# A change to a kernel

A Trainium2 kernel in raw Bass. Each change is traced through the code before it is run; then its result is given, and at the end why.

## The inputs

From the reference program:

~~~python
D_MODEL = 1024
BATCH = 1
SEQ = 256
DEPTH = 4
DEC_BATCH = 8
DEC_SEQ = 1
PAST_LEN = 1024
PAGE_SIZE = 128
N_MIXERS = 3
N_LAYERS_NSA = (DEPTH + 2) // 3
N_LAYERS_HGRN = (DEPTH + 1) // 3
N_LAYERS_SSD = DEPTH // 3
ADA_CHUNKS = 6
NORM_EPS = 1e-6
D_FF = 4 * D_MODEL
NSA_HEADS = 16
NSA_HEAD_DIM = D_MODEL // NSA_HEADS
NSA_KV_HEADS = 4
NSA_GROUP = NSA_HEADS // NSA_KV_HEADS
CMP_STRIDE = 16
CMP_LEN = 2 * CMP_STRIDE
CMP_HIDDEN = 2 * NSA_HEAD_DIM
SEL_BLOCK = 64
SEL_TOP_N = 16
WINDOW = 512
WIN_Q_BLOCK = 128
SEL_Q_BLOCK = 16
NSA_Q_W = NSA_HEADS * NSA_HEAD_DIM
NSA_KV_W = NSA_KV_HEADS * NSA_HEAD_DIM
NSA_IN_W = NSA_Q_W + 6 * NSA_KV_W + 3 * NSA_HEADS
REL_BUCKETS = 32
REL_MAX_DIST = 128
HG_EXPAND = 128
HG_HEADS = D_MODEL // HG_EXPAND
HG_DK = HG_EXPAND
HG_DV = D_MODEL // HG_HEADS
HG_CHUNK = 64
HG_IN_W = 2 * HG_HEADS * HG_DK + 2 * HG_HEADS * HG_DV
SSD_D_INNER = 2 * D_MODEL
SSD_HEAD_DIM = 64
SSD_HEADS = SSD_D_INNER // SSD_HEAD_DIM
SSD_GROUPS = 8
~~~

The reference program's inputs, by name, type and shape:

~~~text
x_prompt: float32 [1, 256, 1024]
x_sample: float32 [8, 1, 1024]
cache_nsa_kv: float32 [2, 80, 128, 4, 4, 64]
cache_nsa_win: float32 [2, 8, 512, 2, 4, 64]
state_hgrn: float32 [1, 8, 8, 128, 128]
state_ssd: float32 [1, 8, 32, 64, 128]
state_ssd_conv: float32 [1, 8, 3, 4096]
page_table: int32 [8, 8]
c_prompt: float32 [1, 1024]
c_sample: float32 [8, 1024]
rel_bias: float32 [32, 16]
hgrn_lower_bounds: float32 [4, 1024]
w_ada: float32 [4, 1024, 6144]
b_ada: float32 [4, 6144]
norm_gains: float32 [4, 4, 1024]
w_mlp_in: float32 [4, 1024, 4096]
w_mlp_out: float32 [4, 4096, 1024]
nsa_w_in: float32 [2, 1024, 2608]
nsa_cmp_pos: float32 [2, 2, 32, 64]
nsa_cmp_w1: float32 [2, 2, 2048, 128]
nsa_cmp_w2: float32 [2, 2, 128, 64]
nsa_w_out: float32 [2, 1024, 1024]
hg_w_in: float32 [1, 1024, 4096]
hg_norm: float32 [1, 128]
hg_w_out: float32 [1, 1024, 1024]
ssd_w_in: float32 [1, 1024, 6176]
ssd_conv_w: float32 [1, 4, 4096]
ssd_conv_b: float32 [1, 4096]
ssd_dt_bias: float32 [1, 32]
ssd_a_log: float32 [1, 32]
ssd_d: float32 [1, 32]
ssd_norm: float32 [1, 2048]
ssd_w_out: float32 [1, 2048, 1024]
~~~

## The kernel

This version passes the check below. Parts that the changes do not touch are left out, as marked.

~~~python
import math
from contextlib import ExitStack
import numpy as np
import concourse.bass as bass
from concourse import mybir
F32 = mybir.dt.float32
I32 = mybir.dt.int32
ALU = mybir.AluOpType
ACT = mybir.ActivationFunctionType
AX = mybir.AxisListType
D = 1024
DT = D // 128
SEQ = 256
NB = 8
T = SEQ + NB
# ... lines 16 to 25 left out
HEADS = 16
KV = 4
HD = 64
GRP = HEADS // KV
CMP = 16
# ... lines 31 to 43 left out
ZT = SSD_I // 128
# ... lines 45 to 57 left out
def _constants():
    p = np.arange(128)
    wide, at = [], {}
    def put(name, a):
        a = np.asarray(a, np.float32).reshape(128, -1)
        at[name] = (sum(x.shape[1] for x in wide), a.shape[1])
# ... lines 64 to 76 left out
    put("group_sum", s // GRP == t // GRP)
# ... lines 78 to 97 left out
        self.sem, self.base, self.given = sem, 0, 0
    def at(self, k):
        return self.base + k
    def on(self, instruction, by=1, times=1):
# ... lines 102 to 111 left out
def bc(ap, axis, n):
    ap = ap.unsqueeze(axis)
    shape = list(ap.shape)
    shape[axis] = n
    return ap.broadcast_to(shape)
def hybrid_trunk(nc, a, outs, consts, stop=None):
    (y_p, y_s, kv_p, kv_s, win_p, win_s, hg_p, hg_s, ssd_p, ssd_s, conv_p, conv_s) = outs
    ctx = ExitStack()
    with ctx:
# ... lines 121 to 144 left out
        PS = ctx.enter_context(nc.psum_tensor("PS", [128, 8, 512], F32))
        def con(name, rows=128):
            o, n = WIDE_AT[name]
            return wide[0:rows, o:o + n]
        ident = con("ident")
        class Place:
            def __init__(self, start=0):
                self.at = start
            def __call__(self, *shape, rows=128):
                n = int(np.prod(shape))
                v = arena[0:rows, self.at:self.at + n]
# ... lines 156 to 179 left out
        stored = signal("stored")
# ... lines 181 to 275 left out
        def stage_prepare():
            P = Place()
            xtok = P(3, D)
            ctok = P(D, rows=C)
            rows = P(6, 128)
            nar = arena[0:32, P.at:P.at + NARROW.shape[1]]
            P.at += NARROW.shape[1]
            relb = P(HEADS, rows=32)
            bd = P(512, rows=HEADS)
# ... lines 285 to 300 left out
            with nc.Block() as block:
                @block.sync
                def _(sp):
                    for dst, src in [(wide[:, :], consts[0]), (nar, consts[1]),
# ... lines 305 to 308 left out
                        loaded.on(sp.dma_start(dst, src), 16)
                    for src, i, r, n in tables:
                        loaded.on(sp.dma_start(rows[r:r + n, i, :], src), 16)
# ... lines 312 to 322 left out
                    stored.on(sp.dma_start(bias_dram[:, 0:nb], mats.rearrange("p a b c -> p (a b c)")), 16)
                    stored.on(sp.dma_start(bias_dram[:, nb:], bcmp.rearrange("p a b c -> p (a b c)")), 16)
                    sp.wait_ge(stored.sem, stored.at(32))
                @block.vector
                def _(v):
# ... lines 328 to 344 left out
                    for i in range(2):
                        src = PS[:, 5, i * 240:(i + 1) * 240].rearrange("p (n h) -> p h n", h=HEADS)
                        step(nc.vector.tensor_tensor(bcmp[:, i], src, bc(cadd[:, i], 1, HEADS), ALU.add))
                    for n in range(8):
                        v.wait_ge(aux_ready.sem, aux_ready.at(3 + n))
                        src = PS[:, 4 + n % 4, :].rearrange("p (h t) -> p h t", h=4)
                        dst = mats[:, n // 4, 4 * (n % 4):4 * (n % 4) + 4, :]
                        if n < 4:
                            ins = nc.vector.tensor_tensor(dst, src, bc(con("causal_add"), 1, 4), ALU.add)
                        else:
                            ins = nc.vector.tensor_copy(dst, src)
# ... lines 356 to 363 left out
                    step(nc.vector.tensor_tensor(lbe, lbs, bc(lbt[:, 0], 1, DEPTH), ALU.subtract))
# ... lines 365 to 371 left out
                    step(nc.vector.tensor_tensor(lbe, lbe, bc(lbt[:, 1], 1, DEPTH), ALU.mult))
# ... lines 373 to 385 left out
                def _(pe):
                    pe.wait_ge(loaded.sem, loaded.at(16 * 19))
                    for n, (i, r, o) in enumerate(spans):
                        if n >= 4:
                            pe.wait_ge(mm_taken.sem, mm_taken.at(n - 3))
                        mm_ready.on(nc.tensor.transpose(PS[:, n % 4, 0:r], rows[0:r, i, :], ident[0:r, 0:r]))
# ... lines 392 to 430 left out
        def ada_bias(l, bank, i, first, turn):
            dst = mod[:, l % 2, bass.ds(i * turn + first, 4), :]
            bias = par[:, bass.ds(i * turn + (128 + l * 48 + first), 4)]
            src = PS[:, bank, 0:128].rearrange("p (m c) -> p m c", c=32)[:, :, 0:C]
            return nc.vector.tensor_tensor(dst, src, bc(bias, 2, C), ALU.add)
# ... lines 436 to 464 left out
        def take_m(s, t, ps):
            s.m_squared.on(nc.scalar.activation(sq[:, t, :], ps, ACT.Square))
            s.m_moved.on(nc.scalar.activation(mT[:, t, :], ps, ACT.Copy))
# ... lines 468 to 485 left out
        def post_dve(v, s, l, which, moved=None):
# ... lines 487 to 489 left out
            step(nc.vector.tensor_tensor(coef_post[:, :, :], md[:, part * DT:(part + 1) * DT, :],
                                         bc(gain(l, which), 2, C), ALU.mult))
# ... lines 492 to 496 left out
            def scale(p):
                m = mT[:, 2 * p:2 * p + 2, :]
                dve_step.on(nc.vector.tensor_tensor(m, m, bc(rstd[:, :], 1, 2), ALU.mult))
# ... lines 500 to 507 left out
        def pre_dve(v, s, l, which, after_post, early=None):
# ... lines 509 to 513 left out
            step(nc.vector.tensor_tensor(coef_pre[:, :, :], coef_pre[:, :, :], bc(gain(l, which), 2, C), ALU.mult))
# ... lines 515 to 521 left out
            def scale(p):
                s.x_scaled.on(nc.vector.tensor_tensor(hT[:, 2 * p:2 * p + 2, 0:SEQ], xT[:, 2 * p:2 * p + 2, 0:SEQ],
                                                      bc(rstd[:, 0:SEQ], 1, 2), ALU.mult))
            scale(0)
            step(nc.vector.tensor_tensor(samples, samples, bc(rstd[:, SEQ:T], 1, DT), ALU.mult))
# ... lines 527 to 554 left out
        def mlp_parts(l, h, s):
# ... lines 556 to 567 left out
            left, right = slice(0, HALF), slice(HALF, T)
# ... lines 569 to 690 left out
            def act_part(act):
                step = stepper(act, act_step)
                for n in range(8):
# ... lines 694 to 696 left out
                    mlp_copied.on(nc.scalar.activation(m1, both(0), ACT.Copy))
# ... lines 698 to 702 left out
                for i in range(2):
                    n = 11 + 4 * i
                    act.wait_ge(mlp_product.sem, product_done(n, 1))
                    mlp_copied.on(nc.scalar.activation(n1, both(0), ACT.Copy))
                    for tiles, columns, done in ((slice(2, 4), slice(0, T), 6), (slice(0, 2), left, 7), (slice(0, 2), right, 8)):
                        act.wait_ge(mlp_sums.sem, mlp_sums.at(56 + 8 * i + done))
                        t = slice(4 * i + tiles.start, 4 * i + tiles.stop)
# ... lines 710 to 730 left out
            def dve_part(v):
# ... lines 732 to 746 left out
                def add(dst, x, y):
                    mlp_sums.on(nc.vector.tensor_tensor(dst, x, y, ALU.add))
# ... lines 749 to 825 left out
        def output_parts(s):
# ... lines 827 to 846 left out
            def sp_part(sp):
                sp.wait_ge(mm_taken.sem, mm_taken.at(6))
                stored.on(sp.dma_start(y_p[0].rearrange("(i p) n -> p i n", p=128), ytok[:, 0:2, :]), 16)
                stored.on(sp.dma_start(y_s[:, 0, :], ytok[0:NB, 2, :]), 16)
                sp.wait_ge(stored.sem, stored.at(32))
# ... lines 852 to 885 left out
        def page_numbers(sp, at, engine=mybir.EngineType.SP):
# ... lines 887 to 893 left out
        def pages(sp, L, items, engine=mybir.EngineType.SP):
            for n in range(0, len(items), 4):
                numbers = page_numbers(sp, [b * PAGES + j for b, j, r, dst, sig in items[n:n + 4]], engine)
                for number, (b, j, r, dst, sig) in zip(numbers, items[n:n + 4]):
                    page = cache_pages[bass.ds(number + L * N_PHYS, 1), :, r, :].rearrange("g t n -> (g t) n")
                    sig.on(sp.dma_start(dst, page), 16)
# ... lines 900 to 910 left out
        def nsa_places():
# ... lines 912 to 916 left out
            p["qpad"] = P(NB, 2, 32)
            p["vnew"] = P(2 * KV * HD, rows=NB)
            p["pos"] = P(2)
            p["sample_end"] = P.at
            p["qT"] = P(2, GRP, T)
            p["kT_sel"] = P(2, T)
            p["kT_win"] = P(2, T)
            p["kc_p"] = P(2, N_CMP_P)
# ... lines 925 to 930 stand in the diff
                ins = nc.tensor.matmul(PS[32 * x:32 * x + NB, bank, 0:128], hT[:, k, SEQ:T],
                                       w[:, k, x * 128:(x + 1) * 128], start=k == 0, stop=k == 7)
            return ins
        cmp_weighted = signal("cmp_weighted")
        pos_terms = [rstd[:, 128 * r:128 * r + 128] for r in range(2)]
        def nsa_in_parts(l, h):
            L = l // 3
            p = nsa_places()
# ... lines 939 to 944 left out
            kv = p["kv"]
            def sp_part(sp):
# ... lines 947 to 957 left out
                stored.on(sp.dma_start(kv_p[L, 0].rearrange("(i p) r k d -> p i (r k d)", p=128),
                                       kv[:, 0:2, 0:1024]), 16)
                stored.on(sp.dma_start(kv_s[L, :, 0].rearrange("b r k d -> b (r k d)"), kv[0:NB, 2, 0:1024]), 16)
                stored.on(sp.dma_start(win_p[L, 0].rearrange("(i p) r k d -> p i (r k d)", p=128),
                                       kv[:, 0:2, 1024:1536]), 16)
                stored.on(sp.dma_start(win_s[L, :, WIN - 1].rearrange("b r k d -> b (r k d)"),
                                       kv[0:NB, 2, 1024:1536]), 16)
            def pe_part(pe):
# ... lines 966 to 992 left out
                for j, c0 in enumerate((512, 640, 1024, 1152)):
                    b = j % 4
                    for m in range(3):
                        r = 128 if m < 2 else NB
                        ins = nc.tensor.transpose(PS[:, b, m * 128:m * 128 + r], kv[0:r, m, c0:c0 + 128],
                                                  ident[0:r, 0:r])
                    pt_ready.on(ins)
            def act_part(act):
                for n in range(np_):
                    act.wait_ge(plan[n][0].sem, plan[n][1])
                    if n < 8:
                        half = 64 * (n // 2 % 2)
                        for e in range(2):
                            ins = nc.scalar.activation(p["qT"][half:half + 64, n // 4, 2 * (n % 2) + e, :],
                                                       PS[64 * e:64 * e + 64, n % 4, 0:T], ACT.Copy,
                                                       scale=HD ** -0.5)
                    else:
                        u, m = divmod(n - 8, 3)
                        if m < 2:
                            ins = nc.scalar.activation(kv[:, m, u * UC:(u + 1) * UC], PS[:, n % 4, :], ACT.Copy)
                        else:
                            for x in range(4):
                                ins = nc.scalar.activation(kv[0:NB, 2, u * UC + 128 * x:u * UC + 128 * x + 128],
                                                           PS[32 * x:32 * x + NB, n % 4, 0:128], ACT.Copy)
# ... lines 1017 to 1021 left out
            def dve_part(v):
# ... lines 1023 to 1027 left out
                    weight_position(v, mT_flat[:, 0:2048].rearrange("p (j e) -> p j e", j=16), L, 0, j, cmp_weighted.at(j))
                v.wait_ge(in_taken.sem, in_taken.at(8))
                for par2 in range(2):
                    for at in range(2):
                        for h in range(2):
                            rows = slice(64 * h, 64 * h + 64)
                            dst = p["qpad"][rows, par2::2, at, par2 * 16 + 8 * at + 4 * h:par2 * 16 + 8 * at + 4 * h + 4]
                            src = p["qT"][rows, at, :, SEQ + par2:T:2].rearrange("p g b -> p b g")
# ... lines 1036 to 1043 stand in the diff
            st["used"] += 5
            return sp_part, pe_part, act_part, dve_part
        bias_near, bias_far = signal("bias_near"), signal("bias_far")
        nb = 2 * HEADS * 128
        bias_mats = bias_dram[:, 0:nb].rearrange("p (i h n) -> p i h n", i=2, h=HEADS)
        bias_cmp = bias_dram[:, nb:].rearrange("p (i h n) -> p i h n", i=2, h=HEADS)
        def prompt_bias(p):
            kv = p["kv"]
            near = kv[:, 0:2, 0:GRP * 128].rearrange("p i (g n) -> p i g n", g=GRP)
            bcmp = kv[:, 2, 0:2 * HEADS * N_CMP_P].rearrange("p (i h n) -> p i h n", i=2, h=HEADS)
# ... lines 1054 to 1062 left out
        def stage_nsa_compress(l):
# ... lines 1064 to 1072 left out
            rows = lambda g: 128 if g < 4 else SEQ // CMP
            fc = [0, 256, 256, 512, 288]
            def compressed(act, n):
# ... lines 1076 to 1078 left out
                if r == 0:
                    src = PS[:, b, 0:256].rearrange("p (a n) -> p a n", a=2)
                    if g < 4:
                        ins = nc.scalar.activation(
                            p["kc_s"][:, :, 2 * g:2 * g + 2, 0:N_CMP_S],
                            src[:, :, 0:126].rearrange("p a (b n) -> p a b n", b=2), ACT.Copy)
                    else:
                        ins = nc.scalar.activation(p["kc_p"], src[:, :, 0:N_CMP_P], ACT.Copy)
                elif g < 4:
                    ins = nc.scalar.activation(p["vc_s"][0:63, 2 * g:2 * g + 2, :],
                                               PS[0:63, b, :].rearrange("p (b n) -> p b n", b=2), ACT.Copy)
                else:
                    ins = nc.scalar.activation(p["vc_p"][0:N_CMP_P, :], PS[0:N_CMP_P, b, 0:256], ACT.Copy)
                out_taken.on(ins)
            def regroup(i, h, t):
                n, x = divmod(i, 8)
                jj, b = divmod(x, 2)
                R = rows(order[n][0])
                src = PS[64 * h:64 * h + 64, 4 + i % 4, t * 256:(t + 1) * 256]
                if R == 128:
                    src = src.rearrange("p (a c u q) -> p u a q c", a=2, c=8, u=2)
                    for u in range(2):
                        dst = xt[64 * t:64 * t + 64, jj + 4 * u, :].rearrange("p (a k b q c) -> p a k b q c", a=2, k=2,
                                                                               b=2, c=8)
                        yield dst[:, :, h, b], src[:, u]
                else:
                    dst = xt[64 * t:64 * t + 64, jj + 4 * b, :].rearrange("p (a k n) -> p a k n", a=2, k=2)[:, :, h]
                    yield dst[:, :, 0:R], src.rearrange("p (a n) -> p a n", a=2)[:, :, 0:R]
            with nc.Block() as block:
                @block.sync
                def _(sp):
                    loaded.on(sp.dma_start(w1[1], a["nsa_cmp_w1"][L, 1].rearrange("(j p) e -> p j e", p=128)), 16)
                    chunk_pages(sp, L, 1, G)
                    sp.wait_ge(stored.sem, stored.at(0))
                    near, bcmp = prompt_bias(p)
                    bias_near.on(sp.dma_start(near, bias_mats[:, :, 0:GRP, :]), 16)
# ... lines 1115 to 1127 left out
                def _(pe):
# ... lines 1129 to 1131 left out
                    def turn(n, j):
                        i = 8 * n + j
                        g, r = order[n]
                        R = rows(g)
# ... lines 1136 to 1203 left out
                def _(v):
# ... lines 1205 to 1208 left out
                    for i in range(8 * len(order)):
                        v.wait_ge(pt_ready.sem, pt_ready.at(i + 1))
                        for t in range(2):
                            for dst, src in regroup(i, 0, t):
                                ins = nc.vector.tensor_copy(dst, src)
# ... lines 1214 to 1221 left out
                @block.scalar
                def _(act):
                    def regroups(i0, i1):
                        for i in range(i0, min(i1, 8 * len(order))):
                            act.wait_ge(pt_ready.sem, pt_ready.at(i + 1))
                            for t in range(2):
                                for dst, src in regroup(i, 1, t):
# ... lines 1229 to 1238 stand in the diff
                            act.wait_ge(aux_taken.sem, aux_taken.at(n + 1))
                        act.wait_ge(mm_ready.sem, mm_ready.at(n + 1))
                        given.on(nc.scalar.activation(hid[:, 0:m], PS[:, n % 2, 0:m], ACT.Gelu_apprx_tanh,
                                                      bias=p["pos"][:, r:r + 1]))
                    compressed(act, len(order) - 1)
            end_stage()
        def sample_places(l):
# ... lines 1246 to 1249 left out
            d["S"] = P(1602)
# ... lines 1251 to 1272 left out
        def stage_nsa_prompt(l):
            L = l // 3
            d = sample_places(l)
            p = nsa_places()
            P = p["rest"]
            kv, gates = p["kv"], p["gates"]
            near, bcmp = prompt_bias(p)
            later = P(2, HEADS - GRP, 128)
            S = P(3, GRP, 2, 256)
# ... lines 1282 to 1288 stand in the diff
            with nc.Block() as block:
                @block.sync
                def _(sp):
                    bias_far.on(sp.dma_start(later, bias_mats[:, :, GRP:, :]), 16)
                    o0 = NARROW_AT["past"][0]
                    loaded2.on(sp.dma_start(d["oh"], consts[1][:, o0:o0 + 1090]), 16)
                    loaded2.on(sp.dma_start(d["relb16"], a["rel_bias"]), 16)
                    for x in range(2):
                        for c in range(4):
                            src = a["cache_nsa_win"][L, 2 * c + x, :, 0].rearrange("(i p) k d -> p i (k d)", p=128)
                            k_loaded[x].on(sp.dma_start(d["K"][x][:, c], src), 16)
                @block.tensor
                def _(pe):
                    def scores(n):
                        k, i = groups[n]
# ... lines 1304 to 1314 stand in the diff
                                                   p["kc_p"][rows, at, :], start=True, stop=True)
                        scores_ready.on(ins)
                    def turn(n):
                        k, i = groups[n]
                        for g in range(GRP + 1):
                            x = 5 * n + g
                            if x >= 2:
                                pe.wait_ge(pt_taken.sem, pt_taken.at(x - 1))
                            pe.wait_ge(probs_ready.sem, probs_ready.at(x + 1))
                            if g == 0:
                                for h in range(GRP):
                                    ins = nc.tensor.transpose(PS[0:N_CMP_P, 5 + x % 2, h * 128:(h + 1) * 128],
                                                              Sc[:, n % 3, h, 0:N_CMP_P], ident)
                            else:
                                for r in range(2):
                                    for kt in range(i + 1):
                                        ins = nc.tensor.transpose(
                                            PS[:, 5 + x % 2, (2 * r + kt) * 128:(2 * r + kt + 1) * 128],
                                            S[:, n % 3, g - 1, r, kt * 128:(kt + 1) * 128], ident)
                            pt_ready.on(ins)
                    def output(n):
# ... lines 1336 to 1338 left out
                        for half in range(2):
# ... lines 1340 to 1342 left out
                            for g, o in pair:
                                nc.tensor.matmul(o, p["vc_p"][0:N_CMP_P, k * HD:(k + 1) * HD], PTc[0:N_CMP_P, g, :],
                                                 start=True, stop=False)
                            pe.wait_ge(pt_taken.sem, pt_taken.at(5 * n + 2 * half + 3))
                            for r in range(2):
                                for kt in range(i + 1):
                                    c0 = (768, 1280)[r] + k * HD
                                    for g, o in pair:
                                        ins = nc.tensor.matmul(o, kv[:, kt, c0:c0 + HD], PT[:, g, 2 * r + kt, :],
                                                               start=False, stop=r == 1 and kt == i)
# ... lines 1353 to 1361 left out
                def _(v):
                    step = stepper(v, dve_step)
                    v.wait_ge(bias_near.sem, bias_near.at(0))
                    def logits(n):
                        k, i = groups[n]
                        if n == 2:
                            v.wait_ge(bias_far.sem, bias_far.at(16))
                        b = n % 3
                        v.wait_ge(scores_ready.sem, scores_ready.at(n + 1))
# ... lines 1371 to 1379 stand in the diff
                        scores_taken.given += 1
                        nk = 128 * (i + 1)
                        mx = view(n, 0)
                        nc.vector.tensor_reduce(mx[:, :, 1:3], S[:, b, :, :, 0:nk], AX.X, ALU.max)
                        step(nc.vector.tensor_reduce(mx[:, :, 0:1], Sc[:, b, :, 0:N_CMP_P], AX.X, ALU.max))
                        max_ready.on(nc.vector.tensor_scalar_mul(small[:, b, 0, :], small[:, b, 0, :], -1.0))
                    logits(0)
                    logits(1)
                    for n, (k, i) in enumerate(groups):
                        b, nk = n % 3, 128 * (i + 1)
# ... lines 1390 to 1392 left out
                        step(nc.vector.tensor_tensor(c, c, bc(cmul[:, i], 1, GRP), ALU.mult))
# ... lines 1394 to 1398 left out
                        probs_ready.on(nc.vector.tensor_tensor(c, c, fac[:, :, 0:1].broadcast_to([128, GRP, N_CMP_P]),
                                                               ALU.mult))
                        for g in range(GRP):
                            s = S[:, b, g, :, 0:nk]
                            probs_ready.on(nc.vector.tensor_tensor(s, s, bc(fac[:, g, 1:3], 2, nk), ALU.mult))
# ... lines 1404 to 1406 left out
                def _(act):
                    def exps(n):
                        k, i = groups[n]
                        b, nk = n % 3, 128 * (i + 1)
                        act.wait_ge(max_ready.sem, max_ready.at(n + 1))
                        for g in range(GRP):
                            for r in range(2):
                                s = S[:, b, g, r, 0:nk]
# ... lines 1415 to 1419 left out
                    def weights(n):
                        k, i = groups[n]
                        nk = 128 * (i + 1)
                        if n:
                            act.wait_ge(out_ready.sem, out_ready.at(n))
                        for g in range(GRP + 1):
                            x = 5 * n + g
                            act.wait_ge(pt_ready.sem, pt_ready.at(x + 1))
                            if g == 0:
                                ins = nc.scalar.activation(PTc[0:N_CMP_P].rearrange("p g n -> p (g n)"),
                                                           PS[0:N_CMP_P, 5 + x % 2, :], ACT.Copy)
                            else:
                                src = PS[:, 5 + x % 2, :].rearrange("p (r n) -> p r n", r=2)[:, :, 0:nk]
                                dst = PT[:, g - 1, :, :].rearrange("p b n -> p (b n)")\
                                    .rearrange("p (r n) -> p r n", r=2)[:, :, 0:nk]
                                ins = nc.scalar.activation(dst, src, ACT.Copy)
                            pt_taken.on(ins)
                    def outputs(n):
                        k, i = groups[n]
                        act.wait_ge(out_ready.sem, out_ready.at(n + 1))
                        out_taken.on(nc.scalar.activation(
                            hT[:, 2 * k:2 * k + 2, i * 128:(i + 1) * 128],
                            PS[:, 7, 0:256].rearrange("p (t n) -> p t n", t=2), ACT.Copy))
# ... lines 1443 to 1450 left out
        def stage_nsa_sample(l):
# ... lines 1452 to 1456 left out
            S, PT, osb = d["S"], d["PT"], d["osb"]
            Ss, Sw, Sc = S[:, 0:1025], S[:, 1026:1539], d["imp"]
            cmp_s = S[:, 1536:1602]
# ... lines 1460 to 1467 left out
            with nc.Block() as block:
# ... lines 1469 to 1488 left out
                def _(pe):
# ... lines 1490 to 1502 left out
                    def turn(i):
                        x, at = divmod(i, 2)
# ... lines 1505 to 1517 left out
                    def scores(i):
                        x, at = divmod(i, 2)
# ... lines 1520 to 1567 left out
                    for r in range(2):
                        output(d["pn"][:, r * 128:(r + 1) * 128],
                               lambda c: bc(p["vnew"][:, r * 256:(r + 1) * 256], 1, 2), NB)
# ... lines 1571 to 1593 left out
                def _(v):
                    step = stepper(v, dve_step)
                    v.wait_ge(loaded2.sem, loaded2.at(0))
                    bias_ready.on(nc.vector.tensor_copy(d["relb"].rearrange("p (b h) -> p b h", b=NB),
                                                        bc(d["relb16"], 1, NB)))
                    v.wait_ge(aux_ready.sem, aux_ready.at(1))
                    step(nc.vector.tensor_tensor(d["gtmp"], PS[:, 4, 0:48].rearrange("p (a h) -> p a h", a=3),
                                                 bc(con("pick_head"), 1, 3), ALU.mult))
# ... lines 1602 to 1644 left out
                    for h in range(2):
                        lo = 64 * (1 - h)
                        rivals = PS[:, h, lo:lo + 448].rearrange("p (s n) -> p s n", n=64)
                        dst = Ss[:, 512 * h + lo:512 * h + lo + 448].rearrange("p (s n) -> p s n", n=64)
                        nc.vector.tensor_tensor(dst, rivals, bc(drop[:, 7 * h:7 * h + 7], 2, 64), ALU.add)
# ... lines 1650 to 1680 left out
                    for dst, src in place(0):
                        nc.vector.tensor_copy(dst, src)
                @block.scalar
                def _(act):
                    def keys(i):
                        for c in (0, 1):
# ... lines 1687 to 1689 left out
                            dst, src = key(i, c)
                            pt_taken.on(nc.scalar.activation(dst, src, ACT.Copy))
# ... lines 1692 to 1709 left out
                    sel_probs2.on(nc.scalar.activation(Ss[:, 512:1025], Ss[:, 512:1025], ACT.Copy, scale=fc[:, 1:2]))
                    act.wait_ge(sel_turned.sem, sel_turned.at(2))
                    sel_weights2.on(nc.scalar.activation(PT[:, 4:8, :].rearrange("p j n -> p (j n)"), PS[:, 1, :], ACT.Copy))
                    act.wait_ge(out_turned.sem, out_turned.at(2))
                    for dst, src in place(1):
                        nc.scalar.activation(dst, src, ACT.Copy)
# ... lines 1716 to 1789 left out
        def in_parts(plan_units, take, h, act_extra=None):
# ... lines 1791 to 1820 left out
            def act_part(act):
                n = 0
                for u, kind in enumerate(plan_units):
                    for m in range(per[u]):
                        act.wait_ge(plan[n][0].sem, plan[n][1])
                        r = T if kind == "fm" else 512
                        rows = 128 if kind == "fm" or m < 2 else NB
                        in_taken.on(take(u, m, PS[0:rows, n % 4, 0:r], rows))
# ... lines 1829 to 1835 left out
        def mixer_hgrn(l, h_signals):
# ... lines 1837 to 1850 left out
            def take(u, m, ps):
# ... lines 1852 to 1855 left out
                if u < 6:
                    return nc.scalar.activation(v_tok[:, m, (u - 4) * UC:(u - 3) * UC], ps, ACT.Copy)
# ... lines 1858 to 1884 left out
            def act_part(act):
                n = 0
                for u, kind in enumerate(units_in):
                    for m in range(4 if kind == "fm" else 3):
# ... lines 1889 to 1891 left out
                        else:
                            for x in range(4):
                                ins = nc.scalar.activation(v_tok[0:NB, 2, (u - 4) * UC + 128 * x:(u - 4) * UC + 128 * x + 128],
                                                           PS[32 * x:32 * x + NB, n % 4, 0:128], ACT.Copy)
# ... lines 1896 to 1926 left out
            def rest():
                masks = con("levels").rearrange("p (l n) -> p l n", l=len(LEVELS) + 1)
                halves_of = [ring[:, (n0 + 10 + i) % SLOTS, :, :].rearrange("p k n -> p (k n)") for i in range(2)]
                S = [halves_of[h // 4][:, (h % 4) * 1024:(h % 4 + 1) * 1024].rearrange("p (b n) -> p b n", b=NB)
                     for h in range(HG_H)]
                with nc.Block() as block:
                    @block.sync
                    def _(sp):
                        src = a["state_hgrn"][0].rearrange("b h k v -> k h b v")
                        for h in range(HG_H):
                            loaded.on(sp.dma_start(S[h], src[:, h]), 16)
                    @block.vector
                    def _(v):
                        step = stepper(v, dve_step)
                        for n, (m, i) in enumerate(levels):
# ... lines 1942 to 1947 left out
                            for b in range(2 if i is None else 4):
# ... lines 1949 to 1953 left out
                                else:
                                    ins = nc.vector.copy_predicated(
                                        A[:, b // 2, 4 * (b % 2):4 * (b % 2) + 4, :],
                                        bc(masks[:, i, :], 1, 4).bitcast(I32), src.rearrange("p (h n) -> p h n", h=4))
                                scores_taken.on(ins)
                        for b in range(4):
# ... lines 1960 to 1962 left out
                            scores_taken.on(nc.vector.copy_predicated(
                                A[:, b // 2, 4 * (b % 2):4 * (b % 2) + 4, :], bc(masks[:, 7, :], 1, 4).bitcast(I32),
# ... lines 1965 to 1971 left out
                    def _(act):
# ... lines 1973 to 1976 left out
                        out_taken.on(nc.scalar.activation(hT[:, :, 0:SEQ], PS[:, :, 0:SEQ], ACT.Copy))
                    @block.tensor
                    def _(pe):
                        for n, (m, i) in enumerate(levels + [(0, 7)]):
# ... lines 1981 to 1985 left out
                            for b in range(2 if i is None else 4):
# ... lines 1987 to 1989 left out
                                for h in range(4):
                                    if i is None:
                                        hh, s, t = 4 * b + h, slice(0, 128), slice(128, 256)
                                    else:
                                        hh = 4 * (b % 2) + h
                                        s = t = slice((b // 2) * 128, (b // 2) * 128 + 128)
# ... lines 1996 to 1999 left out
                        for h in range(HG_H):
                            hv = slice(h * 128, (h + 1) * 128)
# ... lines 2002 to 2009 left out
                kt_s = P(D, rows=NB)
                P.at = after_A
                vm = [P(NB, 512, rows=NB) for _ in range(2)]
                with nc.Block() as block:
                    @block.sync
                    def _(sp):
                        dst = hg_s[0].rearrange("b h k v -> k h b v")
                        for h in range(HG_H):
                            if h == 2:
                                sp.wait_ge(mm_taken.sem, mm_taken.at(6))
                                stored.on(sp.dma_start(hg_p[0, 0].rearrange("h k v -> k h v"), s_p), 16)
                            sp.wait_ge(given.sem, given.at(h + 1))
                            stored2.on(sp.dma_start(dst[:, h], S[h]), 16)
                        sp.wait_ge(stored2.sem, stored2.at(128))
                        sp.wait_ge(stored.sem, stored.at(16))
                    @block.scalar
                    def _(act):
                        for b in range(NB):
                            ins = nc.scalar.activation(vm[1][:, b, :], v_tok[0:NB, 2, 512:1024], ACT.Copy,
                                                       scale=ident[0:NB, b:b + 1])
                        aux_made.on(ins)
                    def outer_out(pe, h):
                        pe.wait_ge(given.sem, given.at(h + 1))
                        for b in range(NB):
                            ins = nc.tensor.matmul(PS[:, 6, h * NB + b:h * NB + b + 1], S[h][:, b, :],
# ... lines 2035 to 2037 left out
                    def _(pe):
# ... lines 2039 to 2048 left out
                        for h in range(HG_H):
                            hv = slice(h * 128, (h + 1) * 128)
# ... lines 2051 to 2072 left out
                    def _(v):
# ... lines 2074 to 2087 left out
                        for r in range(2):
                            for h in range(4):
                                hh = 4 * r + h
                                for x in range(2):
                                    i = 2 * hh + x
                                    v.wait_ge(pt_ready.sem, pt_ready.at(i + 1))
                                    for y in range(4):
                                        b = 4 * x + y
                                        ins = nc.vector.scalar_tensor_tensor(
                                            S[hh][:, b, :], S[hh][:, b, :], f[:, hh, SEQ + b:SEQ + b + 1],
# ... lines 2098 to 2152 left out
        def mixer_ssd(l, h_signals):
# ... lines 2154 to 2158 left out
            dt = P(T, rows=32)
            cum = P(T, rows=32)
            dec = P(T, rows=32)
# ... lines 2162 to 2167 left out
            absx = P(T, rows=32)
            P = Place(0)
            prev_tok = P(CONV, rows=3 * NB)
# ... lines 2171 to 2174 left out
            def sp_part(sp):
# ... lines 2176 to 2182 left out
                for half in range(2):
                    sp.wait_ge(conv_moved.sem, conv_moved.at(4 * half + 4))
                    o = 2048 * half
                    stored.on(sp.dma_start(conv_p[0, 0][:, o:o + 2048], conv_tok[half][0:3]), 16)
                    stored.on(sp.dma_start(conv_s[0, :, 2][:, o:o + 2048], conv_tok[half][3:11]), 16)
                sp.wait_ge(stored.sem, stored.at(64))
            def pe_part(pe):
                for n in range(48):
                    u, m = divmod(n, 4)
# ... lines 2192 to 2219 left out
            def act_part(act):
# ... lines 2221 to 2224 left out
                for n in range(48):
                    act.wait_ge(plan[n][0].sem, plan[n][1])
                    ps = PS[:, n % 4, 0:T]
                    if n < CT:
                        nc.scalar.activation(raw[:, n, :], ps, ACT.Copy)
# ... lines 2230 to 2233 left out
                    if n == 3:
# ... lines 2235 to 2239 left out
                        for i in range(2):
                            act.wait_ge(aux_ready.sem, aux_ready.at(2 + i))
                            prev_moved.on(nc.scalar.activation(prev[:, 16 * i:16 * i + 16, :].rearrange("p t i -> p (t i)"),
                                                               PS[:, 5 + i, 0:384], ACT.Copy))
# ... lines 2244 to 2250 left out
            def dve_part(v):
# ... lines 2252 to 2276 left out
                step(nc.vector.tensor_tensor(s, raw[:, :, SEQ:T], bc(conv_w[:, 3], 2, NB), ALU.mult))
                step(nc.vector.tensor_tensor(s, s, bc(conv_b, 2, NB), ALU.add))
                for i in range(3):
                    step(nc.vector.tensor_tensor(tmp, prev[:, :, i::3], bc(conv_w[:, i], 2, NB), ALU.mult))
# ... lines 2281 to 2289 left out
            def rest():
# ... lines 2291 to 2293 left out
                bc_tok = P(2 * SSD_G * SSD_N, rows=NB)
                halves = [ring[:, (n0 + 13 + i) % SLOTS, :, :].rearrange("p k n -> p (k n)")[:, 2048 * x:2048 * x + 2048]
                          for i in range(3) for x in range(2)]
                S = [x.rearrange("p (j n) -> p j n", j=ZT) for x in halves[0:4]]
# ... lines 2298 to 2301 left out
                with nc.Block() as block:
                    @block.sync
                    def _(sp):
                        for b in range(4):
                            state_in[b].on(sp.dma_start(S[b], state[b]), 16)
# ... lines 2307 to 2334 left out
                    def _(v):
# ... lines 2336 to 2340 left out
                        for n in range(16):
                            v.wait_ge(mm_ready.sem, mm_ready.at(n + 1))
                            c = (n // 2) * 512
                            if n < 8:
                                ins = nc.vector.tensor_tensor(
                                    xdt[:, n % 2, c:c + 512].rearrange("p (h d) -> p h d", d=64),
                                    PS[:, n % 4, :].rearrange("p (h d) -> p h d", d=64),
                                    bc(tok[:, 0, n % 2, (n // 2) * 8:(n // 2) * 8 + 8], 2, 64), ALU.mult)
# ... lines 2349 to 2361 left out
                with nc.Block() as block:
                    @block.sync
                    def _(sp):
                        for b in range(NB):
                            sp.wait_ge(updated.sem, updated.at(2 * b + 2))
                            if b and b + 3 < NB:
                                sp.wait_ge(stored2.sem, stored2.at(16 * b))
                                sp.wait_ge(read_out.sem, read_out.at(2 * b))
                                state_in[(b + 3) % 4].on(sp.dma_start(S[(b + 3) % 4], state[b + 3]), 16)
                            stored2.on(sp.dma_start(state_out[b], S[b % 4]), 16)
                        sp.wait_ge(mm_taken.sem, mm_taken.at(4))
                        stored.on(sp.dma_start(ssd_p[0, 0].rearrange("(j e) p n -> (e p) j n", e=2), s_p), 16)
                        sp.wait_ge(stored2.sem, stored2.at(16 * NB))
                        sp.wait_ge(stored.sem, stored.at(16))
                    @block.tensor
                    def _(pe):
# ... lines 2378 to 2403 left out
                        def output(g):
# ... lines 2405 to 2407 left out
                            for h in range(4):
                                hh = slice((4 * g + h) * 64, (4 * g + h + 1) * 64)
# ... lines 2410 to 2442 left out
                    def _(v):
# ... lines 2444 to 2465 left out
                        def sample(b, h):
                            x = 2 * b + h
                            s = S[b % 4][:, 8 * h:8 * h + 8, :]
# ... lines 2469 to 2474 left out
                            cc = bc(PS[:, 6, :].rearrange("p (g n) -> p g n", n=128), 2, 2)
# ... lines 2476 to 2482 left out
                        for g in range(SSD_G):
                            v.wait_ge(exp_ready.sem, exp_ready.at(g + 1))
                            probs_ready.on(nc.vector.tensor_tensor(W[g % 2], W[g % 2], bc(cb, 1, 4), ALU.mult))
# ... lines 2486 to 2492 left out
                        for i in range(2):
# ... lines 2494 to 2496 left out
                            given.on(nc.vector.tensor_tensor(x, x, bc(tok[:, 2, i, :], 2, 64), ALU.mult))
# ... lines 2498 to 2501 left out
                    def _(act):
                        def mask(b, h):
# ... lines 2504 to 2506 left out
                            mask_ready.on(nc.scalar.activation(masked[h], bc_tok[:, 512 * h:512 * h + 512], ACT.Copy,
                                                               scale=ident[0:NB, b:b + 1]))
                        def decay(b):
                            act.wait_ge(state_in[b % 4].sem, state_in[b % 4].at(16 * (b // 4)))
                            for h in range(2):
                                for i in range(8):
                                    s = S[b % 4][:, 8 * h + i, :]
                                    ins = nc.scalar.activation(s, s, ACT.Copy, scale=hx[:, 8 * h + i, b:b + 1])
# ... lines 2515 to 2520 left out
                        for r in range(2):
                            act.wait_ge(dx_turned.sem, dx_turned.at(r + 1))
                            dx_moved.on(nc.scalar.activation(dxT[:, 1024 * r:1024 * r + 1024].rearrange("p (x n) -> p x n", x=2),
                                                             PS[0:NB, 4 + 2 * r:6 + 2 * r, :], ACT.Copy))
# ... lines 2525 to 2674 left out
~~~

## The check

Each version is built for the chip and then run in the instruction-level simulator with its race detector on. The run must end, and the outputs must be finite and agree with the reference within bounds. A version can fail by a data race, a semaphore race, a deadlock, NaN or inf, wrong values, a read of memory that it has not written, or a refusal by the build. The simulator fills memory that was never written with NaN and refuses most reads of bytes that still belong to an earlier tile. The race detector takes semaphore waits and drains, with what follows from them, as order. Queue order serves between TensorE's matmuls and transposes, except in the row-tile case below; on another engine it does not order a compute instruction's write after an earlier compute instruction's read, whatever the distance. It also counts as data races, when nothing orders them, two engines on one PSUM bank and 32-partition quadrant, reads included; two matmuls from different row tiles of one tiling mode into one bank and quadrant; and two Pool instructions in which different Q7 cores both read or both write the same 16 partitions, the cores being counted from each operand's start partition. A wait on an engine's compute instruction covers its earlier compute instructions. Most reads of SBUF or PSUM bytes last written under another tensor's name are refused, padding included.

## Change 1, to the kernel above

~~~diff
--- before.py
+++ after.py
@@ -925,6 +925,8 @@
             p["vc_p"] = P(KV * HD)
             p["kv"] = P(3, 6 * KV * HD)
             p["rest"] = P
+            p["qS"] = [[p["kv"][:, g // 2, (512, 1024)[g % 2]:(768, 1280)[g % 2]] for g in range(GRP)],
+                       [p["kv"][:, 2, 512 + 256 * g:768 + 256 * g] for g in range(GRP)]]
             return p
         def sample_columns(bank, w, k):
             for x in range(4):
@@ -1036,8 +1038,12 @@
                             nc.vector.tensor_copy(dst, src)
                 for j in range(4):
                     v.wait_ge(pt_ready.sem, pt_ready.at(j + 1))
-                    dst = (p["kT_sel"], p["kT_win"])[j // 2]
-                    nc.vector.tensor_copy(dst[:, j % 2, :], PS[:, j, 0:T])
+                    if j < 2:
+                        nc.vector.tensor_copy(p["kT_sel"][:, j, :], PS[:, j, 0:T])
+                    else:
+                        for x in range(2):
+                            nc.vector.tensor_copy(p["kT_win"][64 - 64 * x:128 - 64 * x, j % 2, :],
+                                                  PS[64 * x:64 * x + 64, j, 0:T])
                     nc.vector.tensor_copy(p["kc_s"][:, j % 2, :, 64 + j // 2], PS[:, j, SEQ:T])
                 nc.vector.tensor_copy(p["vnew"][:, 0:256], kv[0:NB, 2, 768:1024])
                 nc.vector.tensor_copy(p["vnew"][:, 256:512], kv[0:NB, 2, 1280:1536])
@@ -1229,10 +1235,16 @@
                                     ins = nc.scalar.activation(dst, src, ACT.Copy)
                             pt_taken2.on(ins)
                     regroups(0, 8)
+                    act.wait_ge(stored.sem, stored.at(0))
                     for n, (g, r) in enumerate(order):
                         regroups(8 * n + 8, 8 * n + 12)
                         if n:
                             compressed(act, n - 1)
+                        if 1 <= n < 9:
+                            at, x = divmod(n - 1, 4)
+                            for h in range(2):
+                                nc.scalar.activation(p["qS"][at][x][64 - 64 * h:128 - 64 * h],
+                                                     p["qT"][64 * h:64 * h + 64, at, x, 0:SEQ], ACT.Copy)
                         regroups(8 * n + 12, 8 * n + 16)
                         m = 504 if g < 4 else KV * N_CMP_P
                         if n < 2:
@@ -1282,7 +1294,7 @@
             Sc = P(3, GRP, 16)
             small = P(3, 3, GRP * 3)
             PT = P(GRP, 4, 128)
-            PTc = kv[:, 2, 512:1024].rearrange("p (g n) -> p g n", g=GRP)
+            PTc = P(GRP, 128)
             groups = [(k, i) for k in range(KV) for i in range(2)]
             cmul = con("cmp_mul").rearrange("p (i n) -> p i n", i=2)
             view = lambda n, j: small[:, n % 3, j, :].rearrange("p (g r) -> p g r", g=GRP)
@@ -1304,11 +1316,13 @@
                         rows, nk, at = slice(64 * (k % 2), 64 * (k % 2) + 64), 128 * (i + 1), k // 2
                         if n:
                             pe.wait_ge(scores_taken.sem, scores_taken.at(n))
+                        other = slice(64 - 64 * (k % 2), 128 - 64 * (k % 2))
                         for g in range(GRP):
-                            q = p["qT"][rows, at, g, i * 128:(i + 1) * 128]
-                            nc.tensor.matmul(PS[:, g, 0:nk], q, p["kT_sel"][rows, at, 0:nk], start=True, stop=True)
-                            nc.tensor.matmul(PS[:, g, 256:256 + nk], q, p["kT_win"][rows, at, 0:nk],
-                                             start=True, stop=True)
+                            o = slice(256 * (g % 2), 256 * (g % 2) + nk)
+                            nc.tensor.matmul(PS[:, g // 2, o], p["qT"][rows, at, g, i * 128:(i + 1) * 128],
+                                             p["kT_sel"][rows, at, 0:nk], start=True, stop=True)
+                            nc.tensor.matmul(PS[:, 2 + g // 2, o], p["qS"][at][g][other, i * 128:(i + 1) * 128],
+                                             p["kT_win"][other, at, 0:nk], start=True, stop=True)
                         for g in range(GRP):
                             ins = nc.tensor.matmul(PS[:, 4, g * 16:g * 16 + N_CMP_P],
                                                    p["qT"][rows, at, g, i * 128:(i + 1) * 128],
@@ -1371,9 +1385,10 @@
                         if n >= 3:
                             v.wait_ge(pt_ready.sem, pt_ready.at(5 * (n - 2)))
                         for kt in range(i + 1):
-                            src = PS[:, 0:4, :].rearrange("p g (r n) -> p g r n", r=2)[:, :, :, kt * 128:(kt + 1) * 128]
+                            src = PS[:, 0:4, :].rearrange("p (r x) (e n) -> p r (x e) n", r=2, e=2)[:, :, :, kt * 128:(kt + 1) * 128]
                             m = later[:, i - kt, 4 * k - 4:4 * k, :] if k else near[:, i - kt]
-                            nc.vector.tensor_tensor(S[:, b, :, :, kt * 128:(kt + 1) * 128], src, bc(m, 2, 2), ALU.add)
+                            nc.vector.tensor_tensor(S[:, b, :, :, kt * 128:(kt + 1) * 128].rearrange("p g r n -> p r g n"), src,
+                                                    bc(m, 1, 2), ALU.add)
                         src = PS[:, 4, 0:64].rearrange("p (g n) -> p g n", g=GRP)[:, :, 0:N_CMP_P]
                         step(nc.vector.tensor_tensor(Sc[:, b, :, 0:N_CMP_P], src, bcmp[:, i, 4 * k:4 * k + 4, :], ALU.add))
                         v.sem_inc(scores_taken.sem, 1)
~~~

### Trace

1. The hunks, in order.
- H1, `nsa_places`: new name `p["qS"]`, eight [128, 256] views inside `kv`. `qS[0][g]` = `kv[:, g//2, 512:768]` or `1024:1280`; `qS[1][g]` = `kv[:, 2, 512+256g : 768+256g]`.
- H2, `nsa_in_parts` DVE: `kT_win` is written with its partition halves swapped, from PSUM banks 2 and 3.
- H3, compress ACT: a new wait on `stored`, and 16 Copy activations from `qT` into `qS`, halves swapped, for n = 1..8.
- H4, prompt: `PTc` leaves `kv[:, 2, 512:1024]` for `P(GRP, 128)`.
- H5, `scores`: selected scores go to banks 0 and 1 from `rows`; window scores go to banks 2 and 3 from `other`.
- H6, `logits`: banks 0 to 3 are read as (r, x, e); the destination and `bc` axis are reordered.

2. What `qS` overwrites.
- `qS[0]`: g0 `kv[:,0,512:768]`, g1 `kv[:,0,1024:1280]`, g2 `kv[:,1,512:768]`, g3 `kv[:,1,1024:1280]`.
- `qS[1]` covers `kv[:,2,512:1536]`.
- Later readers in the prompt stage: `output` reads `kv[:, kt, c0:c0+HD]` with c0 = 768 or 1280 plus k·64, kt ≤ 1, so columns 768:1024 and 1280:1536 of slabs 0 and 1. These are disjoint from `qS`.
- `near` is `kv[:,0:2,0:512]`, disjoint.
- `bcmp` is `kv[:,2,0:2·16·N_CMP_P]`. The prepare stage uses 240 = 16·15, so N_CMP_P = 15 and the end is 480, below 512.
- The old `PTc` would have overlapped `qS[1][0:2]`; H4 moves it. It grows the arena by 512 floats, 2 KiB per partition. The total cannot be formed from the printed lines.
- The earlier readers are the transposes of columns 512..767 and 1024..1279, the `vnew` copies, and the four stores. The engine reads sit in an earlier block; the body of `end_stage` is left out. The stores end with no printed wait in `sp_part`, so they need a wait of their own. `act.wait_ge(stored.sem, stored.at(0))` supplies it, at the same value SP waits for before its own DMA overwrites `near`. With `at(k)` = base + k, this is the count given up to the stage start, taking in all four stores. The write after the DMA read is ordered.

3. H3 loop. `regroup` and `compressed` use g in 0..4 and r in 0..1, which implies 10 entries in `order` (its line is left out).
- n=1 gives (at, x) = (0,0); n=5 gives (1,0); n=8 gives (1,3). All eight views are written.
- Each takes h=0: partitions 0:64 to 64:128, and h=1: 64:128 to 0:64, 256 columns each. `qS` is fully written, including rows 8..127 of slab 2.
- `qT` was written by ACT with a partition shift of the same kind (`PS[64*e:...]` into `half:half+64`). Start partitions are 0 and 64; the operands are SBUF float32, legal for ScalarE.
- Neighbours on ACT touch `xt`, `kc_*`, `vc_*` and `hid`, not `qS` or `qT`. Whether the compress stage keeps scratch inside `kv` columns 512 and up lies in left-out lines. The printed use of `kv` there is `near` and `bcmp` only.
- The copies carry no signal, but later ACT instructions increment `pt_taken2`, `given` and `out_taken`, and the stage ends before PE reads `qS`.

4. H2.
- j=2: x=0 copies bank 2 rows 0:64 to `kT_win[64:128, 0]`; x=1 copies rows 64:128 to `[0:64, 0]`. j=3 does the same into index 1. The writes are disjoint.
- Head k's window key lay at rows 64·(k%2) and now lies at 64−64·(k%2), which is `other`.
- The sample columns of the window keys go through `kc_s[..., 64 + j//2]`, copied unswapped from PSUM. No other printed line reads `kT_win`; the sample stage is mostly left out.

5. H5 values. For k=1, i=1, g=3: rows 64:128, `other` 0:64, at 0, nk 256, o = 256:512.
- The selected matmul writes bank 1, columns 256:512.
- The window matmul writes bank 3 using `qS[0][3][0:64, 128:256]`. That view holds `qT[64:128, 0, 3]` by h=1 of step 3, which is the right query. Its `kT_win[0:64, 0]` holds head 1.
- Two `start=True` matmuls share each bank on disjoint columns. The Trainium skill, page PSUM — Partial Sum Buffer, states that a first matmul clears the written-bits and not the data. Nothing accumulates here, so both results stand.

6. Row tiles.
- Within one group, banks 0, 1 and 4 are written only from tile `rows`, and banks 2 and 3 only from tile `other`. No bank is shared between tiles. The same page warns that different row tiles must not reach one bank at once, and this layout respects that.
- Across groups, the tile for a bank flips at n = 2, 4, 6. Can scores(2) from rows 64:128 overlap scores(1) from rows 0:64 in bank 0? `pe.wait_ge(scores_taken.sem, scores_taken.at(n))` follows DVE's `logits(n-1)`. That in turn waited on `scores_ready.at(n)`, raised by the last matmul of scores(n−1), which covers the earlier ones. Ordered.
- `turn` uses banks 5 and 6 and `output` uses bank 7, apart from these.

7. H6.
- Bank = 2r + x, column = 256e + n, and g = 2x + e matches `g // 2` and `g % 2` in H5.
- Merging `(x e)`: the x stride is 512 and the e stride is 256 with count 2, so they merge into one stride of 256 with count 4. The pattern is [128, 2, 4, 128], with four dims as before.
- The destination becomes p r g n, shape [128, 2, 4, 128]. `m` is [128, 4, 128]; `bc(m, 1, 2)` gives [128, 2, 4, 128]. All shapes agree.
- For i=0, kt=0 reads columns 0:128 and 256:384, both written. For i=1 the whole of each bank is written and read.
- One PSUM input only. The `step` on the `Sc` add comes before `sem_inc(scores_taken)` and covers the earlier DVE reads of banks 0 to 3.

8. H4. `PTc` is written by ACT in `weights` (rows 0:15, all 512 columns) before PE reads `PTc[0:N_CMP_P, g, :]`, under unchanged waits. Could it meet the SP loads into `d["K"]` and `d["oh"]`? `sample_end` and the use of `ring` are partly left out. `PTc` is allocated last from `rest`, directly after `PT`, and no printed line places anything else there.

9. Weighing. No printed line shows a fault. The riskiest new access is ACT's write of `qS` over `kv` bytes still being read by the output stores; `act.wait_ge(stored.sem, stored.at(0))` closes it. The remaining risks are arena space for the extra 2 KiB and unseen scratch in the compress stage. The forecast is a pass.

Verdict before the run: it passes the check (chance of passing: 77 in 100).

### Result

The version passed the check. It also gave the right result on a Trainium2 chip.

## Why change 1 passed

A near version failed with a data race:

~~~text
PsumBankConflict: PSUM bank conflict (core 0): PE WRITE(PS) and the earlier PE WRITE(PS) both use PSUM bank 2, partitions 0-31, and nothing orders them: the earlier instruction is PE instruction #1265 and engine PE is only synchronized with PE instructions through #1263. PSUM collision: two Tensor Engine matmuls from different row tiles (stationary operands at SBUF partitions 64 and 0, tiling mode 64x128) write the same PSUM bank quadrant (partitions 0-127 and 0-127) without ordering. The PE array runs different row tiles of one tiling mode concurrently; on trn2 this is NRT error 1004 (PSUM_COLLISION) at 4 or more fp32 columns per matmul and silently wrong sums at 1-2 columns.
[cut]
~~~

From that version to this one:

~~~diff
--- before.py
+++ after.py
@@ -1319,8 +1319,8 @@
                         other = slice(64 - 64 * (k % 2), 128 - 64 * (k % 2))
                         for g in range(GRP):
-                            w = (g + 2) % GRP
-                            nc.tensor.matmul(PS[:, g, 0:nk], p["qT"][rows, at, g, i * 128:(i + 1) * 128],
+                            o = slice(256 * (g % 2), 256 * (g % 2) + nk)
+                            nc.tensor.matmul(PS[:, g // 2, o], p["qT"][rows, at, g, i * 128:(i + 1) * 128],
                                              p["kT_sel"][rows, at, 0:nk], start=True, stop=True)
-                            nc.tensor.matmul(PS[:, w, 256:256 + nk], p["qS"][at][w][other, i * 128:(i + 1) * 128],
+                            nc.tensor.matmul(PS[:, 2 + g // 2, o], p["qS"][at][g][other, i * 128:(i + 1) * 128],
                                              p["kT_win"][other, at, 0:nk], start=True, stop=True)
                         for g in range(GRP):
@@ -1386,7 +1386,8 @@
                             v.wait_ge(pt_ready.sem, pt_ready.at(5 * (n - 2)))
                         for kt in range(i + 1):
-                            src = PS[:, 0:4, :].rearrange("p g (r n) -> p g r n", r=2)[:, :, :, kt * 128:(kt + 1) * 128]
+                            src = PS[:, 0:4, :].rearrange("p (r x) (e n) -> p r (x e) n", r=2, e=2)[:, :, :, kt * 128:(kt + 1) * 128]
                             m = later[:, i - kt, 4 * k - 4:4 * k, :] if k else near[:, i - kt]
-                            nc.vector.tensor_tensor(S[:, b, :, :, kt * 128:(kt + 1) * 128], src, bc(m, 2, 2), ALU.add)
+                            nc.vector.tensor_tensor(S[:, b, :, :, kt * 128:(kt + 1) * 128].rearrange("p g r n -> p r g n"), src,
+                                                    bc(m, 1, 2), ALU.add)
                         src = PS[:, 4, 0:64].rearrange("p (g n) -> p g n", g=GRP)[:, :, 0:N_CMP_P]
                         step(nc.vector.tensor_tensor(Sc[:, b, :, 0:N_CMP_P], src, bcmp[:, i, 4 * k:4 * k + 4, :], ALU.add))
~~~

The change sends the selected and the window score matmuls through different row tiles: `rows` for `kT_sel`, `other` for `kT_win`. No semaphore stands between them inside `scores`, so the bank choice is what keeps them apart. The Trainium skill, page PSUM — Partial Sum Buffer, states that different row tiles must not reach one bank at the same time; the message applies the same rule.

The passing lines split the banks by tile: `PS[:, g // 2, o]` gives banks 0 and 1 to `rows`, and `PS[:, 2 + g // 2, o]` gives banks 2 and 3 to `other`. The tile of a bank flips only between groups, behind `pe.wait_ge(scores_taken.sem, scores_taken.at(n))`.

The near version wrote `PS[:, g, 0:nk]` from `rows` and `PS[:, w, 256:256 + nk]` from `other`, with `w = (g + 2) % GRP`. For k=0, trip g=0 writes bank 2 from partition 64 and trip g=2 writes bank 2 from partition 0. That fits the message: bank 2, "SBUF partitions 64 and 0". This is likely the pair, as the message names no source lines. Disjoint columns did not help. Before the change both matmuls of a bank used `rows`, so queue order served. `logits` rereads the banks as `(r x) (e n)` to match the new layout.

The trace in hindsight. Step 6 decided it: it assigned banks 0, 1 and 4 to `rows`, banks 2 and 3 to `other`, and closed the flips at n = 2, 4, 6 with the `scores_taken` wait.

Steps resting on left-out lines: step 2 (`end_stage`, the base of `stored`, the arena total), step 3 (10 entries in `order`, scratch inside `kv`), step 4 (readers of `kT_win` in the sample stage), step 8 (what lies after `PT`). The result settles the two doubts named last: the extra 2 KiB fits, and no scratch clash with `qS` was reported or spoiled the outputs.

To carry over. When a change moves some matmuls to another row tile so that they overlap, list the banks each tile writes between two semaphore waits and check that no bank and quadrant appears under both tiles; disjoint columns and queue order do not separate them.
